# A change to a kernel

A Trainium2 kernel in Tile. Each change is traced through the code before it is run; then its result is given, and at the end why.

## The inputs

From the reference program:

~~~python
D_MODEL = 1024
BATCH = 1
SEQ = 1024
DEPTH = 1
DEC_BATCH = 8
DEC_SEQ = 4
PAST_LEN = 8192
PAGE_SIZE = 128
MLSTM_WIDTH = D_MODEL // 2
MLSTM_HEADS = 4
MLSTM_DH = MLSTM_WIDTH // MLSTM_HEADS
MLSTM_CHUNK = 64
SGU_WIDTH = D_MODEL // 4
SGU_HEADS = 4
SGU_DH = SGU_WIDTH // SGU_HEADS
SGU_CHUNK = 128
POOL_WIDTH = D_MODEL - MLSTM_WIDTH - SGU_WIDTH
POOL_WINDOWS = (2, 4, 8, 16)
POOL_GROUPS = len(POOL_WINDOWS)
POOL_DG = POOL_WIDTH // POOL_GROUPS
POOL_BUF = max(POOL_WINDOWS) - 1
PEER_HEADS = 8
PEER_NKEYS = 128
PEER_EXPERTS = PEER_NKEYS ** 2
PEER_TOPK = 16
PEER_DQ = 256
PEER_DK = PEER_DQ // 2
PEER_BLOCK = 128
ALPHA = (2 * DEPTH) ** 0.25
BETA = (8 * DEPTH) ** -0.25
LN_EPS = 1e-5
IN_COLS = 4 * MLSTM_WIDTH + 2 * MLSTM_HEADS + 2 * SGU_WIDTH + POOL_WIDTH
IN_SPLITS = [int(s) for s in np.cumsum([MLSTM_WIDTH] * 4 + [2 * MLSTM_HEADS] + [SGU_WIDTH] * 2 + [POOL_WIDTH])[:-1]]
kernel_name = 'hymba_mlstm_sgu_pool_peer_deepnorm_step'
~~~

The reference program's inputs, by name, type and shape:

~~~text
x_prompt: float32 [1, 1024, 1024]
x_sample: float32 [8, 4, 1024]
state_mlstm_C: float32 [1, 8, 4, 128, 128]
state_mlstm_n: float32 [1, 8, 4, 128]
state_mlstm_m: float32 [1, 8, 4]
state_pool: float32 [1, 8, 15, 256]
c_prompt: float32 [1, 1024]
c_sample: float32 [8, 1024]
w_ada: float32 [1, 1024, 6144]
b_ada: float32 [1, 6144]
w_in: float32 [1, 1024, 2824]
b_gate: float32 [1, 8]
mh_g: float32 [1, 512]
sgu_g: float32 [1, 256]
sgu_b: float32 [1, 256]
w_s: float32 [1, 4, 128, 128]
b_s: float32 [1, 4, 128]
w_pool: float32 [1, 4, 64, 64]
pool_scale: float32 [1, 256]
w_o: float32 [1, 1024, 1024]
ln1_g: float32 [1, 1024]
ln1_b: float32 [1, 1024]
w_pq: float32 [1, 1024, 2048]
peer_keys: float32 [1, 8, 2, 128, 128]
peer_u: float32 [1, 16384, 1024]
peer_v: float32 [1, 16384, 1024]
ln2_g: float32 [1, 1024]
ln2_b: float32 [1, 1024]
~~~

## The kernel

This version passes the check below. Parts that the changes do not touch are left out, as marked.

~~~python
from contextlib import ExitStack
import concourse.bass as bass
import concourse.tile as tile
from concourse import mybir
from concourse._compat import with_exitstack
F32 = mybir.dt.float32
F16 = mybir.dt.float16
BF16 = mybir.dt.bfloat16
I32 = mybir.dt.int32
U32 = mybir.dt.uint32
U16 = mybir.dt.uint16
AF = mybir.ActivationFunctionType
ALU = mybir.AluOpType
AX = mybir.AxisListType
P = 128
D = 1024
KD = D // P
NT = 8
NS = 32
NB = 8
H = 4
DH = 128
EPS = 1e-5
ALPHA = 2.0 ** 0.25
FAR = 1.0e4
LOW = -3.0e38
BUFS = {"ws": 5, "x": 2, "s": 6, "h": 8, "w": 3, "t": 4, D: 1, D // 2: 2}
LAG = 4
AHEAD = {"g_mixed": 1000, "g_routed": 1000, "g_even": 1000, "g_odd": 1000}
SPLIT = 1
COND = "ada", 0
EARLY = "proj", "gate"
LATE = 0
HOLD = {}
AHEAD_S, AHEAD_U, AHEAD_V, AHEAD_F = 2000, 2000, 2000, 4000
NORM, NORM4, KWA, MHA = 0, 0, 0, 0
PHASES = (
    (None, {"g_main": 1.0, "g_even": 0.7, "g_odd": 0.7, "g_mixed": 0.5, "g_routed": 0.5, "g_gather": 0.7}),
    (("routed", 0), {"g_main": 1.0, "g_even": 0.6, "g_odd": 0.6, "g_mixed": 0.6, "g_routed": 0.6, "g_gather": 0.5}),
    ("build", {"g_gates": 0.7, "g_even": 0.5, "g_odd": 0.5, "g_mixed": 0.5, "g_routed": 0.5, "g_gather": 0.7}),
    ("late", {"g_gather": 0.8}),
)
NROW = 6
MB = 2.78
GATHERED = (0, 1, 6, 7, NT)
DENSE = (2, 3, 4, 5)
PASSES = [0, 1], [2, 3, 4, 5, 6, 7, 8]
FRONT = [0, 1], [2, 3], [4, 5], [6]
BACK = [7, NT],
ND = len(DENSE) * P
TB = 32
BB = 16
NL = 6
PRE = [4 * g + 3 for g in range(32)]
GROUP = 4
SW, SU, SV, SG_, SC = 2.0 ** 8, 2.0 ** 8, 2.0 ** 6, 2.0 ** 12, 0.25
CANDS = [(j, 16 // (j + 1)) for j in range(16)]
NCAND = sum(n for _, n in CANDS)
def _cand_blocks():
    blocks, o, j = [], 0, 0
    while j < 16:
        w = 16 // (j + 1)
        n = 1
        while j + n < 16 and 16 // (j + n + 1) == w:
            n += 1
        blocks.append((j, n, w, o))
        o += n * w
        j += n
    return blocks
@with_exitstack
def kernel_body(ctx: ExitStack, tc: tile.TileContext, A, O):
    nc = tc.nc
    mm, tr = nc.tensor.matmul, nc.tensor.transpose
    V, S = nc.vector, nc.scalar
    small = ctx.enter_context(tc.tile_pool(name="small", bufs=1))
    dram = ctx.enter_context(tc.tile_pool(name="dram", bufs=1, space=bass.MemoryType.DRAM))
    psum = ctx.enter_context(tc.tile_pool(name="psum", bufs=1, space=bass.MemoryType.PSUM))
    class Scope:
        def __init__(self, name, side=None):
            self.cm = tc.tile_pool(name=name, bufs=1, side=side)
            self.pool = self.cm.__enter__()
        def close(self):
            self.cm.__exit__(None, None, None)
        def tile(self, name, shape, dtype=F32, bufs=1, tag=None):
            return self.pool.tile(list(shape), dtype, name=name, tag=tag or name, bufs=bufs)
    cur = {"front": Scope("front"), "proj": Scope("proj"), "rows": Scope("rows", "right")}
    def fin(name, n=D):
        if "fin" in cur:
            return cur["fin"].tile(name, (P, n), F32, BUFS[n], f"fin{n}")
        return xslab(name, (P, n)) if n == D else stream(name, (P, n))
    def run(*parts):
        busy = [0.0, 0.0, 0.0]
        parts = [[0.0, i, g, None] for i, g in enumerate(parts)]
        now = 0.0
        late = False
        while parts:
            if "late" in ready and not late:
                late = True
                now = max(busy)
                for x in parts:
                    x[0] = now if x[2].__name__ == "g_gather" else now + LATE
            p = min(x for x in parts if x[3] is None or x[3] in ready)
            if p[3] is not None:
                p[0], p[3] = max(p[0], now), None
            now = p[0]
            ahead = AHEAD.get(p[2].__name__, 0)
            tc.cur_priority -= ahead
            c = next(p[2], "end")
            tc.cur_priority += ahead
            if c == "end":
                parts.remove(p)
            elif c[0] == "wait":
                p[3] = c[1]
            else:
# ... lines 115 to 120 left out
    def xslab(name, shape=(P, D), dtype=F32):
        return cur["front"].tile(name, shape, dtype, BUFS["x"], "x")
    def slab(name, shape=(P, D), dtype=F32):
        return cur["front"].tile(name, shape, dtype, BUFS["s"], "s")
    def stream(name, shape=(P, D)):
        return cur["front"].tile(name, shape, F32, BUFS["ws"], "ws")
    def half(name, shape=(P, 528), dtype=F32):
        return cur["front"].tile(name, shape, dtype, BUFS["h"], "h")
    W = {}
    def bank(name, shape=(P, 512)):
        return psum.tile(list(shape), F32, name=name, tag="f", bufs=5)
    def keep(name, shape, dtype=F32, bufs=1):
        return small.tile(list(shape), dtype, name=name, tag=name, bufs=bufs)
    def work(name, shape, dtype=F32, bufs=1):
        return cur["front"].tile(name, shape, dtype, bufs)
    def load(name, src, dtype=F32, alloc=None):
        t = (alloc or work)(name, src.shape, dtype)
        nc.sync.dma_start(t, src)
        return t
    ada_d = dram.tile([9, 6 * D], F32, name="ada_d")
    ycat_d = dram.tile([NT + 1, P, KD, P], F32, name="ycat_d")
    G_d = dram.tile([ND // TB, P, P, TB], F32, name="G_d")
    qkvo_d = dram.tile([NT + 1, P, 4, 512], F32, name="qkvo_d")
    sd_d = dram.tile([max(len(PRE), 1), P, ND], F32, name="sd_d")
    xd_d = dram.tile([len(DENSE), P, 2, KD, P], F16, name="xd_d")
    x1_d = dram.tile([NT + 1, P, D], F32, name="x1_d")
    x2_d = dram.tile([NT + 1, P, D], F32, name="x2_d")
# ... lines 148 to 152 left out
    S.activation(ce, cT, AF.Exp, scale=-1.0)
    V.tensor_scalar(ce, ce, 1.0, None, op0=ALU.add)
# ... lines 155 to 157 left out
    GB = keep("GB", [P, 2, KD])
    held = {}
# ... lines 160 to 181 left out
        def by_channel(b):
            pt = bank("ps_adaT", (P, 4, P))
            for j in range(4):
                tr(pt[:, j, :], b[:, j * P:(j + 1) * P], ident)
            return pt
# ... lines 187 to 205 left out
    def load_block(c0, w=512, split=True):
        kk = 2048 // w
        r = [[], []] if split else [[]]
        for i in range(0, KD, kk):
            if not split:
                u = cur["proj"].tile("w", (P, kk, w), F32, BUFS["w"])
# ... lines 212 to 214 left out
            u = cur["proj"].tile("w", (P, 2, kk, w), F16, BUFS["w"])
# ... lines 216 to 225 left out
    def product(out, t, w, cs=None):
        n = NS if t == NT else P
        ps = ((0, 0),) if len(w) == 1 else ((0, 0), (0, 1), (1, 0))
        for i, (a, b) in enumerate(ps):
            for k in range(KD):
                x = X_[t][a][:, k, :n]
                y = w[b][k] if cs is None else w[b][k][:, cs]
                mm(out, lhsT=x if cs is None else y, rhs=y if cs is None else x, start=(i + k == 0),
                   stop=(i == len(ps) - 1 and k == KD - 1))
    C = {}
    def load_consts():
        W["g"] = load("w_g", A["w_g"])
        for nm in ("bgT", "cmask", "cmask_s", "id4", "mhgT", "mneg_s", "keep_s", "bmask_s"):
            C[nm] = load(nm, A[nm])
        ones = C["ones"] = work("ones4", [4, P])
        V.memset(ones, 1.0)
        o1 = C["ones1"] = work("ones1", [P, 1])
        V.memset(o1, 1.0)
        V.memset(Cst, 0.0)
    def load_mix_consts():
        mt = cur["proj"].tile
        C["band"] = load("band", A["band0"], alloc=mt)
        for nm in ("bandp", "band_s", "bandb_s", "psT", "wpool", "wsT", "wsT_s"):
            C[nm] = load(nm, A[nm], alloc=mt)
        for nm in ("sgu_g", "sgu_b"):
            C[nm] = mt(nm, [P, 256])
            nc.sync.dma_start(C[nm], A[nm].to_broadcast([P, 256]))
        for nm, n in (("wsT", P), ("wsT_s", NS)):
            nc.gpsimd.affine_select(out=C[nm], in_=C[nm], pattern=[[0, 4], [1, n]], compare_op=ALU.is_ge, fill=0.0,
                                    base=0, channel_multiplier=-1)
        for nm, n in (("bs", P), ("bs_s", NS)):
            b = C[nm] = mt(nm, [P, 2, n])
            for e in range(2):
                for c in range(2):
                    nc.sync.dma_start(b[64 * e:64 * e + 64, c, :], A[nm][2 * c + e:2 * c + e + 1, :].to_broadcast([64, n]))
# ... lines 261 to 263 left out
    Y_ = {}
    top = {}
    ready = set()
    X_ = {}
    def modulated(t):
        n = NS if t == NT else P
        X = xslab("X", (P, KD, n))
# ... lines 271 to 287 left out
        if SPLIT or t not in PASSES[0]:
            d = cur["proj"].tile(f"X{t if t > 1 else 6 + t}", (P, 2, KD, n), F16)
# ... lines 290 to 297 left out
        V.tensor_scalar(ve, v, eps, None, op0=ALU.add)
        V.tensor_scalar(y.bitcast(I32), ve.bitcast(I32), 1, None, op0=ALU.arith_shift_right)
# ... lines 300 to 305 left out
    def heads(a):
        return a.rearrange("p (h c) -> p h c", h=H)
    def g_proj(t, j, w):
        n = NS if t == NT else P
        f = 1.0 / SW if SPLIT or t not in PASSES[0] else 1.0
        d = half("QKVO"[j]) if t == 0 else cur["proj"].tile("out", (P, 512), F32, 2)
# ... lines 312 to 338 left out
        yield 5.2 if SPLIT or t not in PASSES[0] else 6.9, 0, 0.25 * MB
    gates = work("gates", [P, NT + 1, 8])
    def g_rec(t):
        if t > 0:
            yield from wait(("state", t - 1))
        yield from wait((EARLY[t > 1], t))
        smp = t == NT
        n = NS if smp else P
        nb = NB if smp else 1
        L = n // nb
        if t == 0:
            qT, kT, VT = (held.pop((j, "qkvo")) for j in range(3))
            VT = heads(VT)
# ... lines 352 to 363 left out
        R = work("rows", [4, 6, P], bufs=1)
        ri, lf, rb, ra, rm, t0 = (R[:, i, :n] for i in range(6))
        RT = work("rowsT", [4, 4, P], bufs=1)
# ... lines 367 to 369 left out
        S.activation(t0, t0, AF.Exp, scale=-1.0)
        S.activation(t0, t0, AF.Ln, bias=1.0)
        V.scalar_tensor_tensor(out=lf, in0=lf, scalar=0.0, in1=t0, op0=ALU.min, op1=ALU.subtract)
        yield 1.8, 0.3, 0.5 * MB
        kb = C["keep_s"] if smp else C["ones"]
        V.tensor_tensor_scan(out=rb, data0=kb[:, :n], data1=lf, initial=0.0, op0=ALU.mult, op1=ALU.add)
# ... lines 376 to 395 left out
        V.tensor_tensor(out=seg(RT[:, 2, :n]), in0=mpb, in1=seg(rm), op=ALU.subtract)
        S.activation(RT[:, 2, :n], RT[:, 2, :n], AF.Exp)
        V.tensor_tensor(out=seg(RT[:, 1, :n]), in0=seg(RT[:, 0, :n]), in1=mend.to_broadcast([4, nb, L]), op=ALU.subtract)
        S.activation(RT[:, 1, :n], RT[:, 1, :n], AF.Exp)
        dec = work("dec", [4, nb] if smp else [4, 1], bufs=1) if not smp else work("dec_s", [4, nb])
        V.tensor_tensor(out=dec.unsqueeze(2), in0=mp.unsqueeze(2), in1=mend, op=ALU.subtract)
        S.activation(dec, dec, AF.Exp)
        mn = work("m_s" if smp else "m", [4, nb], bufs=2)
        V.tensor_tensor(out=mn.unsqueeze(2), in0=seg(rb)[:, :, L - 1:L], in1=mend, op=ALU.add)
        m_prev[t + 1] = mn
        dg = work("dg_s" if smp else "dg", [4, 4, nb], bufs=1)
        V.tensor_tensor(out=dg, in0=dec.unsqueeze(1).to_broadcast([4, 4, nb]),
                        in1=C["id4"].unsqueeze(2).to_broadcast([4, 4, nb]), op=ALU.mult)
# ... lines 409 to 417 left out
        TT = work("TT", [P, 4, 4], bufs=2)
# ... lines 419 to 422 left out
        WP = half("WP", (P, H, P))
# ... lines 424 to 437 left out
        KW = half("KW", (P, 512))
# ... lines 439 to 445 left out
        HN = half("HN", (P, H, 132))
# ... lines 447 to 481 left out
        ready.add(("state", t))
        yield from wait(("gate", t))
        if t > 0:
            SG = half("SG")
            nc.sync.dma_start(SG[:n, 0:512], qkvo_d[t, :n, 3, :])
        else:
            SG = held.pop((3, "qkvo"))
        SG = SG[:n, 0:512]
        dn = work("dn", [P, 4], bufs=1)
        V.scalar_tensor_tensor(out=dn[:n], in0=HN[:n, :, 128], scalar=-1.0, in1=TT[:n, 3, :], op0=ALU.mult, op1=ALU.max)
        V.tensor_tensor(out=dn[:n], in0=dn[:n], in1=HN[:n, :, 128], op=ALU.max)
# ... lines 493 to 505 left out
        V.tensor_tensor(out=HN[:n, :, 0:128], in0=HN[:n, :, 0:128], in1=SG.rearrange("p (h d) -> p h d", h=H), op=ALU.mult)
        yield 0, 3.8, 0
        Y = y_tile(t, 0)
# ... lines 509 to 518 left out
    def y_tile(t, h):
        if t == 0:
            if t not in Y_:
                Y_[t] = slab("Y", (P, KD, P))
            return Y_[t][:, 4 * h:4 * h + 4, :]
        return half("YA", (P, 4, P)) if h == 0 else heads(cur["proj"].tile("out", (P, 512), F32, 2))
    def y_done(t, h, Y):
        n = NS if t == NT else P
        if t > 0:
            nc.sync.dma_start(ycat_d[t, :, 4 * h:4 * h + 4, :n], Y[:, :, :n])
        ready.add(("y", t, h))
    def g_mixers(t, wvp, wu):
# ... lines 531 to 538 left out
        yield 5.2 if SPLIT or t not in PASSES[0] else 6.9, 0, 0
        VN = mt("VN", [P, 4, 64])
# ... lines 541 to 558 left out
        US = mt("US", [P, 2, P])
# ... lines 560 to 584 left out
        PL = mt("PL", [P, 2, P])
        S.activation(PL[:, :, :n], pp[:, :, :n], AF.Copy)
        yield 1.0, 0, 0
        Y = y_tile(t, 1)
        pb = bank("pb", (P, 2, P))
        ws = C["wsT_s"] if smp else C["wsT"]
# ... lines 591 to 596 left out
        py = bank("py", (P, 2, P))
# ... lines 598 to 601 left out
        V.tensor_tensor(out=Y[:, 2:4, :n], in0=py[:, :, :n], in1=C["psT"].unsqueeze(2).to_broadcast([P, 2, n]), op=ALU.mult)
        y_done(t, 1, Y)
        yield 0.9, 0.4, 0
    def g_state_s(qT, KW, VT, TT, HN, dg):
# ... lines 606 to 609 left out
        mm(pd, lhsT=C["ones"], rhs=dg.rearrange("p h b -> p (h b)"), start=True, stop=True)
# ... lines 611 to 613 left out
        ns = half("ns_s", (P, H, NB))
        for h in range(H):
            CT = xslab("CT_s", (P, NB, P))
# ... lines 617 to 635 left out
        nq = half("nq_s", (P, H, NS))
        V.tensor_tensor(out=nq.rearrange("p h (b i) -> p h b i", b=NB),
                        in0=qT[:, :, :n].rearrange("p h (b i) -> p h b i", b=NB),
                        in1=nT.unsqueeze(3).to_broadcast([P, H, NB, 4]), op=ALU.mult)
# ... lines 640 to 654 left out
        yield 1.5, 1.5, 0
    def bc_row(name, col, t, alloc=slab, n=D):
        s = alloc(name)
        if t < NT:
            nc.sync.dma_start(s[:, 0:n], ada_d[0:1, col:col + n].to_broadcast([P, n]))
        else:
            for i in range(4):
                nc.sync.dma_start(s[i:NS:4, 0:n], ada_d[1:9, col:col + n])
        return s
    def par_row(name, c):
        s = fin(name, c.stop - c.start)
        nc.sync.dma_start(s, A[name][:, c].to_broadcast([P, c.stop - c.start]))
        return s
# ... lines 668 to 673 left out
    X2 = {}
    def normalize(out, x, mv):
        if NORM and "fin2" not in ready:
            V.scalar_tensor_tensor(out=mv[:, 0:1], in0=mv[:, 0:1], scalar=-1.0, in1=mv[:, 1:2], op0=ALU.mult, op1=ALU.mult)
            S.activation(out, x, AF.Identity, scale=mv[:, 1:2], bias=mv[:, 0:1])
        else:
            V.tensor_scalar(out, x, mv[:, 0:1], mv[:, 1:2], op0=ALU.subtract, op1=ALU.mult)
    def normalize4(out, x, mv):
        if NORM4:
            V.scalar_tensor_tensor(out=mv[:, :, 0], in0=mv[:, :, 0], scalar=-1.0, in1=mv[:, :, 1], op0=ALU.mult, op1=ALU.mult)
        for h in range(H):
            if NORM4:
                S.activation(out[:, h], x[:, h], AF.Identity, scale=mv[:, h, 1:2], bias=mv[:, h, 0:1])
            else:
                V.tensor_scalar(out[:, h], x[:, h], mv[:, h, 0:1], mv[:, h, 1:2], op0=ALU.subtract, op1=ALU.mult)
    def ln_rows(z, n, gb=None):
        st = keep("st", [P, 4, 6], bufs=2)
        mv = keep("mv", [P, 4, 2], bufs=2)
        for e in range(2):
            V.bn_stats(st[:n, e, :], z[:n, e * 512:e * 512 + 512])
        V.bn_aggr(mv[:n, 0, :], st[:n, 0:2, :])
        rstd_of(mv[:, 0:1, :], n, 1)
        if gb:
            V.scalar_tensor_tensor(out=z[:n], in0=z[:n], scalar=mv[:n, 0, 0:1], in1=gb[0][:n], op0=ALU.subtract, op1=ALU.mult)
            V.scalar_tensor_tensor(out=z[:n], in0=z[:n], scalar=mv[:n, 0, 1:2], in1=gb[1][:n], op0=ALU.mult, op1=ALU.add)
        else:
            normalize(z[:n], z[:n], mv[:n, 0])
    def g_mix(ts):
        ns = {t: NS if t == NT else P for t in ts}
        py, z = {}, {}
        for t in ts:
            for h in range(2):
                yield from wait(("y", t, h))
            if t > 0:
                Y_[t] = slab("Y", (P, KD, P))
                nc.sync.dma_start(Y_[t][:, :, :ns[t]], ycat_d[t, :, :, :ns[t]])
        for e in range(2):
            for t in ts:
                py[t, e] = bank("py")
            for k in range(0, KD, 2):
                w = stream("wo", (P, 2, 512))
                nc.sync.dma_start(w, A["w_o"][k * P:(k + 2) * P, e * 512:e * 512 + 512].rearrange("(k p) c -> p k c", p=P))
                for t in ts:
                    for j in range(2):
                        mm(py[t, e][:ns[t]], lhsT=Y_[t][:, k + j, :ns[t]], rhs=w[:, j, :], start=(k + j == 0),
                           stop=(k + j == KD - 1))
                yield 1.72 * len(ts), 0, 0.5 * MB
            for t in ts:
                if t not in z:
                    z[t] = slab("z")
                if t == ts[0] or t == NT:
                    g = bc_row("g1", G1 + e * 512, t, stream, 512)
                V.tensor_mul(z[t][:ns[t], e * 512:e * 512 + 512], py[t, e][:ns[t]], g[:ns[t], 0:512])
        for t in ts:
            Y_.pop(t)
            n = ns[t]
            x = slab("x")
            nc.sync.dma_start(x[:n], A["x_s"] if t == NT else A["x"][t * P:(t + 1) * P, :])
            V.scalar_tensor_tensor(out=z[t][:n], in0=x[:n], scalar=ALPHA, in1=z[t][:n], op0=ALU.mult, op1=ALU.add)
# ... lines 733 to 735 left out
            if t < NT:
                x2T = X2[t] = slab("x2T", (P, KD, P))
                for e in range(2):
                    pt = bank("pt", (P, 4, P))
# ... lines 740 to 746 left out
            elif t < NT:
                x2 = slab("x2")
                for e in range(2):
                    pt = bank("pt", (P, 4, P))
                    for j in range(4):
                        tr(pt[:, j, :], x2T[:, 4 * e + j, :], ident)
                    S.activation(x2[:, e * 512:e * 512 + 512], pt.rearrange("p j c -> p (j c)"), AF.Copy)
                nc.sync.dma_start(x2_d[t], x2)
# ... lines 755 to 759 left out
                nc.sync.dma_start(x2_d[t, :n, :], z[t][:n])
                yield 0, 2.3, 0.5 * MB
            if t == NT:
                x2T = X2[t] = slab("x2T", (P, KD, P))
                for e in range(2):
                    pt = bank("pt", (P, 4, P))
                    for j in range(4):
                        k = 4 * e + j
                        tr(pt[:, j, :n], z[t][:n, k * P:(k + 1) * P], ident[:n, :n])
                    S.activation(x2T[:, 4 * e:4 * e + 4, :n], pt[:, :, :n], AF.Copy)
                yield 1.8, 0, 0
    def g_route(ts, early=False):
        ns = {t: NS if t == NT else P for t in ts}
        m = len(ts)
        for t in ts:
            top[t] = (work("TV", [P, 16, 16], F32, BUFS["t"]), work("TI", [P, 16, 16], U16, BUFS["t"]), keep("rt", [P, 2, 8, 16], bufs=6))
        for h in range(8):
            kt = work("keys", [P, 2, P], bufs=2)
            nc.sync.dma_start(kt, A["keysT"][:, 2 * h:2 * h + 2, :])
            sb = [bank("ps", (P, 2, 2, P)) for _ in range((m + 1) // 2)]
            for p in range(2):
                c = 2 * h + p
                w = stream("wpq", (P, KD, P))
                nc.sync.dma_start(w, A["w_pq"][c])
                pq = bank("pqr", (P, 2, P))
                for i, t in enumerate(ts):
                    for k in range(KD):
                        mm(pq[:, i, :ns[t]], lhsT=w[:, k, :], rhs=X2[t][:, k, :ns[t]], start=(k == 0), stop=(k == KD - 1))
                qc = work("qc", (P, 2, P), F32, 2)
                for i, t in enumerate(ts):
                    if i and ns[t] == P:
                        continue
                    j = i + 1
                    while j < m and ns[ts[j]] == ns[t]:
                        j += 1
                    S.activation(qc[:, i:j, :ns[t]], pq[:, i:j, :ns[t]], AF.Copy)
                for i, t in enumerate(ts):
                    mm(sb[i // 2][:ns[t], i % 2, p, :], lhsT=qc[:, i, :ns[t]], rhs=kt[:, p, :], start=True, stop=True)
                yield 1.95 * m, 0, 0.58 * MB
            for i, t in enumerate(ts):
                n = ns[t]
                TV, TI, rt = top[t]
                sc = work("scores", [P, 2, P], F32, 2)
                S.activation(sc[:n], sb[i // 2][:n, i % 2], AF.Copy)
                for p in range(2):
                    c = 2 * h + p
                    v = sc[:n, p, :]
                    V.max(TV[:n, c, 0:8], v)
                    V.max_index(TI[:n, c, 0:8], TV[:n, c, 0:8], v)
                    V.match_replace(out=v, in_to_replace=TV[:n, c, 0:8], in_values=v, imm_value=LOW)
                    V.max(TV[:n, c, 8:16], v)
                    V.max_index(TI[:n, c, 8:16], TV[:n, c, 8:16], v)
                yield 0, 2.0, 0
                if early and h % 4 == 3:
                    yield from g_select(t, n, h - 3, 4)
        ready.add(("scored", ts[0]))
    def g_choice(ts, early=False):
        for t in ts:
            n = NS if t == NT else P
            if not early:
                for h in range(0, 8, 4):
                    yield from g_select(t, n, h, 4)
            G = top[t][2][:, 1]
            S.activation(G[:n], G[:n], AF.Exp)
            sm = work("sm", [P, 8])
            V.tensor_reduce(out=sm[:n], in_=G[:n], axis=AX.X, op=ALU.add)
            V.reciprocal(sm[:n], sm[:n])
            V.tensor_tensor(out=G[:n], in0=G[:n], in1=sm[:n].unsqueeze(2).to_broadcast([n, 8, 16]), op=ALU.mult)
            ready.add(("routed", t))
            yield 0, 0.5, 0
    def g_select(t, n, h0, nh):
        TV, TI, rt = top[t]
        a0, a1 = 2 * h0, 2 * (h0 + nh)
        CA = work("CA", [P, 4, NCAND])[:n]
# ... lines 834 to 843 left out
        TF = work("TF", [P, 8, 16], F16)[:n]
        DI = work("DI", [P, 8, 16], F16)[:n]
        V.tensor_copy(TF, TI[:n, a0:a1])
        V.tensor_copy(DI[:, :, 0:1], TF[:, :, 0:1])
        V.tensor_tensor(out=DI[:, :, 1:16], in0=TF[:, :, 1:16], in1=TF[:, :, 0:15], op=ALU.subtract)
        PR = slab("PR", (P, 8, 16, 16), F16)[:n]
        S.activation(PR, DI.unsqueeze(3).to_broadcast([n, 8, 16, 16]), AF.Copy)
        yield 0, 1.7, 0
        PV = work("PV", [P, 4, 16])[:n]
        PI = work("PI", [P, 4, 16], U32)[:n]
# ... lines 854 to 861 left out
        IF, G = rt[:n, 0, h0:h0 + nh], rt[:n, 1, h0:h0 + nh]
        V.tensor_tensor(out=G, in0=PV, in1=PV[:, :, 0:1].to_broadcast([n, nh, 16]), op=ALU.subtract)
        PF = work("PF", [P, 2, 4, 16], F16)[:n]
        WK = slab("WK", (P, 2, 4, 16, 16), F16)[:n]
        GE, OF = WK[:, 0], WK[:, 1]
        steps = lambda e: rank[:n, e].unsqueeze(1).to_broadcast([n, nh, 16, 16])
        over = lambda a: a.unsqueeze(2).to_broadcast([n, nh, 16, 16])
        def total(X):
            for k in (8, 4, 2, 1):
                V.tensor_add(X[:, :, 0:k, :], X[:, :, 0:k, :], X[:, :, k:2 * k, :])
        V.tensor_copy(PF[:, 0], PI)
        V.tensor_tensor(out=GE, in0=over(PF[:, 0]), in1=steps(0), op=ALU.is_ge)
        V.tensor_tensor(out=OF, in0=GE, in1=steps(1), op=ALU.mult)
        V.tensor_tensor(out=PR[:, 0:8:2], in0=PR[:, 0:8:2], in1=GE, op=ALU.mult)
        total(OF)
        yield 0, 2.8, 0
        V.tensor_tensor(out=PF[:, 1], in0=PF[:, 0], in1=OF[:, :, 0, :], op=ALU.subtract)
        V.tensor_tensor(out=GE, in0=over(PF[:, 1]), in1=steps(2), op=ALU.is_ge)
        V.tensor_tensor(out=PR[:, 1:8:2], in0=PR[:, 1:8:2], in1=GE, op=ALU.mult)
        total(PR)
        V.scalar_tensor_tensor(out=IF, in0=PR[:, 0:8:2, 0, :], scalar=float(P), in1=PR[:, 1:8:2, 0, :], op0=ALU.mult,
                               op1=ALU.add)
# ... lines 884 to 890 left out
        S.activation(t, t, AF.Abs, scale=32.0)
        S.activation(u, u, AF.Abs)
        V.tensor_add(t, t, u)
        V.tensor_reduce(out=scale[:, 0:1], in_=t, axis=AX.X, op=ALU.max)
        e = scale[:, 0:1].bitcast(I32)
        V.tensor_scalar(e, e, 0x7F800000, None, op0=ALU.bitwise_and)
# ... lines 897 to 903 left out
    def g_x_split(i, t):
        x2T = X2[t]
        d = slab("xs", (P, 2, KD, P), F16)
        S.activation(d[:, 0], x2T, AF.Copy, scale=scale[:, 0:1])
        V.scalar_tensor_tensor(out=d[:, 1], in0=x2T, scalar=scale[:, 0:1], in1=d[:, 0], op0=ALU.mult, op1=ALU.subtract)
        nc.sync.dma_start(xd_d[i], d)
        ready.add(("split", t))
        yield 0, 1.2, 0.5 * MB
    def g_weights(i, t):
        sc = cur["build"]
        if "rep" not in C:
            C["rep"] = sc.tile("rep", [P, P, BB], F16)
            V.tensor_copy(C["rep"], iota16.unsqueeze(2).to_broadcast([P, P, BB]))
        IF, G = (top[t][2][:, e].rearrange("p h j -> p (h j)") for e in range(2))
# ... lines 918 to 920 left out
        ix = sc.tile("ix", [P, 2, P], I32)
# ... lines 922 to 924 left out
        fx = sc.tile("fx", [P, 4, P], F16, 2)
        fl = sc.tile("fl", [P, P], F32, 2)
        V.tensor_copy(fx[:, 0:2, :], ix)
        V.tensor_scalar(fx[:, 2, :], pt[:, 1, :], SG_, None, op0=ALU.mult)
        V.scalar_tensor_tensor(out=fx[:, 3, :], in0=pt[:, 1, :], scalar=SG_, in1=fx[:, 2, :], op0=ALU.mult,
                               op1=ALU.subtract)
        V.tensor_copy(fl, fx[:, 3, :])
        yield 0.4, 1.0, 0
        for b in range(P // BB):
            ab = sc.tile("ab", [P, 3, P, BB], F16, 2)
# ... lines 935 to 942 left out
            if b * BB % TB == 0:
                gs = [sc.tile("gs", [P, 64, TB], F32, 2) for _ in range(2)]
# ... lines 945 to 956 left out
    def scores(ps, us, xd):
        m = 0
        for a, b in ((0, 0), (0, 1), (1, 0)):
            for k in range(KD):
                mm(ps, lhsT=us[a][:, k, :], rhs=xd[:, :, b, k, :], start=(m == 0), stop=(m == 23))
                m += 1
    def g_pre():
        yield from wait("build")
        for t in DENSE:
            yield from wait(("split", t))
        cur["xd"] = Scope("xd", "right")
        xd = cur["xd"].tile("xd", [P, len(DENSE), 2, KD, P], F16)
# ... lines 969 to 984 left out
    def g_dense(sc):
        nch = P
        npair = GROUP // 2
        U, US, GL, PS, COEF, VR, VS, ACC, PO = ({} for _ in range(9))
        xd = C["xd"]
        for i in range(len(DENSE)):
            ACC[i] = sc.tile(f"acc{i}", [P, D])
        def ld_g(q):
            if q < nch // 4:
                w = GL[q] = sc.tile("g8", [P, ND // TB, 4, TB], F32, 2)
                nc.sync.dma_start(w, G_d[:, :, 4 * q:4 * q + 4, :].rearrange("b p c t -> p b c t"))
        todo = [n for n in range(nch) if n not in PRE]
        def ld_u(i):
            if i < len(todo):
                n = todo[i]
                U[n] = sc.tile("u", [P, KD, P], F32, 2)
                nc.sync.dma_start(U[n], A["peer_uT"][n])
        def sp_u(i):
            if i < len(todo):
                n = todo[i]
                u = U.pop(n)
                us = US[n] = sc.tile("us", [P, 2, KD, P], F16, 2)
                S.activation(us[:, 0], u, AF.Copy, scale=SU)
                V.scalar_tensor_tensor(out=us[:, 1], in0=u, scalar=SU, in1=us[:, 0], op0=ALU.mult, op1=ALU.subtract)
        pv3 = A["peer_v"].rearrange("(a b) d -> a b d", b=P)
        def ld_v(x):
            if x < 2 * npair * (nch // GROUP):
                g, e, q = x // (2 * npair), x // npair % 2, x % npair
                VR[x] = sc.tile("v", [P, 2, 512], F32, 2)
                c0 = g * GROUP + 2 * q
                nc.sync.dma_start(VR[x], pv3[:, c0:c0 + 2, e * 512:e * 512 + 512])
        def sp_v(x):
            if x in VR:
                v = VR.pop(x)
                vs = VS[x] = sc.tile("vs", [P, 2, 2, 512], F16, 2 * npair)
                S.activation(vs[:, 0], v, AF.Copy, scale=SV)
                V.scalar_tensor_tensor(out=vs[:, 1], in0=v, scalar=SV, in1=vs[:, 0], op0=ALU.mult, op1=ALU.subtract)
        def ld_s(n):
            if n in PRE:
                PS[n] = sc.tile("act", [P, ND], F32, 3)
                nc.sync.dma_start(PS[n], sd_d[PRE.index(n)])
        def mm_s(n):
            us = US.pop(n)
            PS[n] = bank("psd", (P, len(DENSE), P))
            scores(PS[n], (us[:, 0], us[:, 1]), xd)
        def coef(n):
# ... lines 1031 to 1033 left out
            else:
                ps = ps.rearrange("p i t -> p (i t)")
                t = sc.tile("act", [P, ND], F32, 3)
# ... lines 1037 to 1040 left out
            if n % 2 == 0:
                COEF[n // 2] = sc.tile("coef", [P, 2, 2, ND], F16, 2 * npair)
# ... lines 1043 to 1045 left out
        def out(g, e, i):
            po = PO[g, e, i] = bank("po")
            m = 0
            for c in range(GROUP):
                d = COEF[(g * GROUP + c) // 2][:, c % 2]
                vs = VS[(2 * g + e) * npair + c // 2]
                for a, b in ((0, 0), (0, 1), (1, 0)):
                    mm(po, lhsT=d[:, a, i * P:(i + 1) * P], rhs=vs[:, b, c % 2, :], start=(m == 0), stop=(m == 3 * GROUP - 1))
                    m += 1
        def acc(g, e, i):
            po = PO.pop((g, e, i))
            a = ACC[i][:, e * 512:e * 512 + 512]
            if g == 0:
                V.tensor_scalar(a, po, scale[:, 3:4], None, op0=ALU.mult)
            else:
                V.scalar_tensor_tensor(out=a, in0=po, scalar=scale[:, 3:4], in1=a, op0=ALU.mult, op1=ALU.add)
        def ready_end():
            for i, t in enumerate(DENSE):
                E[i] = cur["fin"].tile(f"e{i}", (P, D))
                nc.sync.dma_start(E[i], x1_d[t])
                yield
            for i in range(len(DENSE)):
                alpha_x1(E[i], P)
                yield
        def end(i):
            z = ACC[i]
            V.tensor_mul(z, z, R["g2"])
            V.tensor_add(z, z, E[i])
            ln_rows(z, P, (R["ln2_g"], R["ln2_b"]))
            nc.sync.dma_start(O["y_p"][DENSE[i] * P:(DENSE[i] + 1) * P, :], z)
        E = {}
# ... lines 1077 to 1093 left out
        last = None
        for j, op in enumerate(ops):
# ... lines 1096 to 1115 left out
            if j > len(ops) - 60 and j % 3 == 0:
                next(more, None)
            last = op
            if op[0] == "o":
                yield 2.58, 0.66, 0
            elif op[1] in PRE:
                yield 0, 2.9, 3.0
            else:
                yield 5.15, 1.77 + 2.2, 3.7
        acc(*last[1:])
        end(last[3])
        yield 0, 5, 0
    fold = load("fold", A["fold"], alloc=keep)
    it32 = half("iota128", (P, P))
    nc.sync.dma_start(it32, A["iota128"])
    iota16 = keep("iota16", [P, P], F16)
    V.tensor_copy(iota16, it32)
    delta = keep("delta", [P, 32, 32], BF16)
    nc.gpsimd.memset(delta, 0.0)
    nc.gpsimd.affine_select(out=delta, in_=delta, pattern=[[1, 32], [-1, 32]], compare_op=ALU.not_equal, fill=1.0, base=0,
                            channel_multiplier=0)
    coef = {}
    def gather(table, idx):
        s = cur["rows"].tile("row", (P, D), F32, NROW)
        nc.gpsimd.indirect_dma_start(out=s[:], out_offset=None, in_=A[table],
                                     in_offset=bass.IndirectOffsetOnAxis(ap=idx, axis=0))
        return s
    def u_items(t):
        smp = t == NT
        n = NS if smp else P
        IF, G = (top[t][2][:, e].rearrange("p h j -> p (h j)") for e in range(2))
        x2 = cur["rows"].tile("x2u", [P, D])
        ii = keep("ii", [P, P], I32, bufs=2)
        sv = keep("sv", [P, P], bufs=2)
        if smp:
            fr = keep("fr", [P, NS])
            for q in range(4):
                nc.sync.dma_start(x2[32 * q:32 * q + 32, :], x2_d[t, :NS, :])
# ... lines 1154 to 1157 left out
        def step(k):
            if not smp and k % 16 == 0:
                V.tensor_copy(ii[:, k:k + 16], IF[:, k:k + 16])
            s = gather("peer_u", ii[:, k:k + 1])
            def use():
                V.scalar_tensor_tensor(out=s, in0=s, scalar=1.0, in1=x2, op0=ALU.mult, op1=ALU.mult,
                                       accum_out=sv[:, k:k + 1])
            return use
        for k in range(NS if smp else P):
            yield lambda k=k: step(k)
        def finish():
            if smp:
                s2 = keep("s2", [NS, P])
                for q in range(4):
                    nc.sync.dma_start(s2[:, 32 * q:32 * q + 32], sv[32 * q:32 * q + 32, :NS])
                a = s2
            else:
                a = sv
            S.activation(a[:n], a[:n], AF.Gelu)
            V.tensor_mul(a[:n], a[:n], G[:n])
            pt = psum.tile([P, 2, P], F32, name="ptc", tag="g", bufs=1)
            tr(pt[:, 0, :n], a[:n], ident[:n, :n])
            tr(pt[:, 1, :n], IF[:n], ident[:n, :n])
            cT_ = keep("cT_", [P, P], bufs=2)
            iT = keep("iT", [P, P], I32, bufs=2)
            V.tensor_copy(cT_[:, :n], pt[:, 0, :n])
            V.tensor_copy(iT[:, :n], pt[:, 1, :n])
            coef[t] = (cT_, iT)
        yield finish
    def v_items(t):
        smp = t == NT
        cT_, iT = coef[t]
        pv = [psum.tile([P, 512], F32, name=f"acc{e}", tag=f"acc{e}", bufs=1) for e in range(2)]
        nj = 8 if smp else 32
        hold = {}
        for j in range(nj):
            for q in range(4):
                def step(j=j, q=q):
                    if j % 2 == 0 and q == 0:
                        ce_ = hold["c"] = cur["rows"].tile("cexp", [P, 2, 4, 32], F32, 2)
                        if smp:
                            cv = cT_[:, 4 * j:4 * j + 8].rearrange("p (j q) -> p j q", q=4)
                            dv = delta[:, 4 * j:4 * j + 8, :].rearrange("p (j q) c -> p j q c", q=4)
                        else:
                            cv = cT_.rearrange("p (q j) -> p j q", q=4)[:, j:j + 2, :]
                            dv = delta[:, j:j + 2, :].unsqueeze(2).to_broadcast([P, 2, 4, 32])
                        V.tensor_tensor(out=ce_, in0=cv.unsqueeze(3).to_broadcast([P, 2, 4, 32]), in1=dv, op=ALU.mult)
                    tok = 4 * j + q if smp else 32 * q + j
                    hold[q % 2] = gather("peer_v", iT[:, tok:tok + 1]), hold["c"][:, j % 2, q, :]
                    if q % 2 == 0:
                        return lambda: None
                    rows = hold[0], hold[1]
                    def add(b, e):
                        g = 32 * (q - 1 + b ^ 2 * e)
                        s, l = rows[b]
                        return mm(pv[e][g:g + 32, :], lhsT=l, rhs=s[:, e * 512:e * 512 + 512], start=(j == 0),
                                  stop=(j == nj - 1), skip_group_check=True)
                    def use():
                        first = add(1, 0)
                        with tc.issue_after(first.ins):
                            add(1, 1)
                            add(0, 0)
                            add(0, 1)
                    return use
                yield step
        def finish():
            src = pv
            if smp:
                src = []
                f = cur["rows"].tile("row", (P, D), F32, NROW)
                fs = [f[:, 0:512], f[:, 512:1024]]
                for e in range(2):
                    (S.activation(fs[e], pv[e], AF.Copy) if e else V.tensor_copy(fs[e], pv[e]))
                yield 0, 1.2, 0
                for e in range(2):
                    b = bank("pfold")
                    mm(b[:NS], lhsT=fold, rhs=fs[e], start=True, stop=True)
                    src.append(b)
                yield 1.8, 0, 0
            if R:
                yield from g_finish(t, NS if smp else P, src)
            else:
                finish_tile(t, NS if smp else P, src)
        yield finish
    R = {}
    def load_rows():
        for nm in ("g2", "ln1_g", "ln1_b", "ln2_g", "ln2_b"):
            R[nm] = cur["fin"].tile("r_" + nm, (P, D))
            nc.sync.dma_start(R[nm], (ada_d[0:1, G2:G2 + D] if nm == "g2" else A[nm]).to_broadcast([P, D]))
    def alpha_x1(x, n):
        V.scalar_tensor_tensor(out=x[:n], in0=x[:n], scalar=ALPHA, in1=R["ln1_g"][:n], op0=ALU.mult, op1=ALU.mult)
        V.scalar_tensor_tensor(out=x[:n], in0=R["ln1_b"][:n], scalar=ALPHA, in1=x[:n], op0=ALU.mult, op1=ALU.add)
    ahead = {}
    def g_ahead(t):
        n = NS if t == NT else P
        x = cur["fin"].tile("x1f", (P, D))
        nc.sync.dma_start(x[:n], x1_d[t, :n, :])
        ahead[t] = x, bc_row("g2s", G2, t, lambda nm: cur["fin"].tile(nm, (P, D))) if t == NT else R["g2"]
        yield
        yield
        alpha_x1(x, n)
        yield
    def g_finish(t, n, src):
        x, g2 = ahead.pop(t)
        z = cur["rows"].tile("row", (P, D), F32, NROW)
# ... lines 1263 to 1276 left out
    def sums_to(z, src):
        S.activation(z[:, 0:512], src[0], AF.Copy)
        for e in range(2):
            S.activation(z[64 * e:64 * e + 64, 512:1024], src[1][64 - 64 * e:128 - 64 * e], AF.Copy)
    def finish_tile(t, n, src):
        z = cur["rows"].tile("row", (P, D), F32, NROW)
# ... lines 1283 to 1306 left out
    def g_main():
        yield from g_ada(0)
        load_consts()
        for ts in PASSES:
            yield from g_first(ts)
        cur["proj"].close()
        cur["build"] = Scope("build")
        ready.add("build")
        for t in DENSE:
            yield from wait(("weights", t))
        yield from wait("chosen")
        yield from wait("pre")
        for t in (NT - 1, NT):
            yield from wait(("y", t, 0))
        flush(0)
        cur["build"].close()
        cur["front"].close()
        cur["dense"] = Scope("dense")
        cur["fin"] = Scope("fin")
        cur["front"] = Scope("late")
        ready.add("late")
        BUFS["ws"] = 2
        BUFS["s"] = 5
        BUFS["t"] = 2
        dense = g_dense(cur["dense"])
        while "last" not in ready:
            yield next(dense)
        flush(0)
        cur["front"].close()
        cur["fin"].close()
        cur["fin"] = Scope("fin2")
        load_rows()
        yield from dense
    def g_first(ts):
        split = SPLIT or ts is not PASSES[0]
        w = load_block(0, split=split)
        if ts is PASSES[0]:
# ... lines 1344 to 1357 left out
    def g_even():
        for t in range(0, NT + 1, 2):
            yield from g_rec(t)
    def g_odd():
        for t in range(1, NT, 2):
            yield from g_rec(t)
    def g_gates():
        yield from wait("build")
        for i, t in enumerate(DENSE):
            yield from wait(("routed", t))
            yield from g_weights(i, t)
            ready.add(("weights", t))
    def g_cond():
        yield from wait(COND)
        yield from g_ada(1)
        yield from g_ada(2)
        yield from g_scale()
    def g_mixed():
        yield from wait(("ada", 2))
        before = None
        for ts in FRONT:
            if before:
                yield from wait(("routing", before[0]))
            yield from g_mix(ts)
            ready.add(("mixed", ts[0]))
            before = ts
        yield from wait("late")
        for ts in BACK:
            yield from g_mix(ts)
            ready.add(("mixed", ts[0]))
            yield from wait(("routed", ts[-1]))
    def g_routed():
        for ts in FRONT + BACK:
            yield from wait(("mixed", ts[0]))
            ready.add(("routing", ts[0]))
            yield from g_route(ts, early=(ts[0] == 0))
    def g_chosen():
        for ts in list(FRONT) + list(BACK):
            yield from wait(("scored", ts[0]))
            yield from g_choice(ts, early=(ts[0] == 0))
            if ts == FRONT[-1]:
                ready.add("chosen")
        ready.add("last")
    pend = []
    def sooner(ahead, f):
        tc.cur_priority -= ahead
        r = f()
        tc.cur_priority += ahead
        return r
    def flush(n):
        while len(pend) > n:
            sooner(*pend.pop(0))
    def g_gather():
        todo = list(GATHERED)
        t = us = vs = None
        nu = nv = iu = iv = 0
        soon = iter(())
        done = []
        while todo or us or vs or done:
            if us is None and todo and (todo[0], 0) in ready and len(done) < 2:
                t = todo.pop(0)
# ... lines 1419 to 1452 left out
            else:
                yield from wait(need or (todo[0], 0))
                continue
            flush(LAG)
            yield c
    run(g_main(), g_even(), g_odd(), g_gates(), g_pre(), g_cond(), g_mixed(), g_routed(), g_chosen(), g_gather())
    for nm in ("fin", "dense", "xd", "rows"):
        cur[nm].close()
def wait(key):
    yield "wait", key
_OUTS = {
    "y_p": (1024, 1024), "y_s": (32, 1024), "C_p": (128, 4, 129), "m_p": (4, 1), "pool_p": (15, 256),
# ... lines 1465 to 1467 left out
def _arrays(np, i):
# ... lines 1469 to 1490 left out
    ws = np.asarray(i["w_s"][0])
# ... lines 1492 to 1497 left out
    a["bs"], a["bs_s"] = f(bs), f(np.tile(bs[:, :4], (1, NB)))
# ... lines 1499 to 1526 left out
    a["mneg_s"] = f(np.tile(np.where(first, LOW, 0.0), (4, 1)))
    a["keep_s"] = f(np.tile(np.where(first, 0.0, 1.0), (4, 1)))
# ... lines 1529 to 1534 left out
def kernel(**inputs):
# ... lines 1536 to 1540 left out
    A = {k: nc.dram_tensor(f"in_{k}", v.shape, F32, kind="ExternalInput").ap() for k, v in arrays.items()}
    O = {k: nc.dram_tensor(f"out_{k}", s, F32, kind="ExternalOutput").ap() for k, s in _OUTS.items()}
# ... lines 1543 to 1557 left out
~~~

## The check

Each version is built for the chip and then run in the instruction-level simulator with its race detector on. The run must end, and the outputs must be finite and agree with the reference within bounds. A version can fail by a data race, a semaphore race, a deadlock, NaN or inf, wrong values, a read of memory that it has not written, or a refusal by the build. The simulator fills memory that was never written with NaN and refuses most reads of bytes that still belong to an earlier tile. Tile gives a tile its slot at its first write; tiles of one tag take their slots in the order in which the code first writes them, while other ready work may be reordered; a deadlock over slots is found when the kernel is built.

## Change 1, to the kernel above

~~~diff
--- before.py
+++ after.py
@@ -38,15 +38,14 @@
     (None, {"g_main": 1.0, "g_even": 0.7, "g_odd": 0.7, "g_mixed": 0.5, "g_routed": 0.5, "g_gather": 0.7}),
     (("routed", 0), {"g_main": 1.0, "g_even": 0.6, "g_odd": 0.6, "g_mixed": 0.6, "g_routed": 0.6, "g_gather": 0.5}),
     ("build", {"g_gates": 0.7, "g_even": 0.5, "g_odd": 0.5, "g_mixed": 0.5, "g_routed": 0.5, "g_gather": 0.7}),
-    ("late", {"g_gather": 0.8}),
+    ("dense", {"g_gather": 0.8}),
 )
 NROW = 6
 MB = 2.78
-GATHERED = (0, 1, 6, 7, NT)
-DENSE = (2, 3, 4, 5)
+GATHERED = (0, 1, 2, 3, NT)
+DENSE = (4, 5, 6, 7)
 PASSES = [0, 1], [2, 3, 4, 5, 6, 7, 8]
-FRONT = [0, 1], [2, 3], [4, 5], [6]
-BACK = [7, NT],
+GROUPS = [0, 1], [2, 3], [4, 5], [6, 7, NT]
 ND = len(DENSE) * P
 TB = 32
 BB = 16
@@ -92,10 +91,10 @@
         busy = [0.0, 0.0, 0.0]
         parts = [[0.0, i, g, None] for i, g in enumerate(parts)]
         now = 0.0
-        late = False
+        dense = False
         while parts:
-            if "late" in ready and not late:
-                late = True
+            if "dense" in ready and not dense:
+                dense = True
                 now = max(busy)
                 for x in parts:
                     x[0] = now if x[2].__name__ == "g_gather" else now + LATE
@@ -237,10 +236,9 @@
         W["g"] = load("w_g", A["w_g"])
         for nm in ("bgT", "cmask", "cmask_s", "id4", "mhgT", "mneg_s", "keep_s", "bmask_s"):
             C[nm] = load(nm, A[nm])
-        ones = C["ones"] = work("ones4", [4, P])
-        V.memset(ones, 1.0)
         o1 = C["ones1"] = work("ones1", [P, 1])
         V.memset(o1, 1.0)
+        C["ones"] = o1[0:4].to_broadcast([4, P])
         V.memset(Cst, 0.0)
     def load_mix_consts():
         mt = cur["proj"].tile
@@ -771,8 +769,9 @@
     def g_route(ts, early=False):
         ns = {t: NS if t == NT else P for t in ts}
         m = len(ts)
+        nq = sum(ns.values())
         for t in ts:
-            top[t] = (work("TV", [P, 16, 16], F32, BUFS["t"]), work("TI", [P, 16, 16], U16, BUFS["t"]), keep("rt", [P, 2, 8, 16], bufs=6))
+            top[t] = (work("TV", [P, 16, 16], F32, BUFS["t"]), work("TI", [P, 16, 16], U16, BUFS["t"]), keep("rt", [P, 2, 8, 16], bufs=8))
         for h in range(8):
             kt = work("keys", [P, 2, P], bufs=2)
             nc.sync.dma_start(kt, A["keysT"][:, 2 * h:2 * h + 2, :])
@@ -781,20 +780,15 @@
                 c = 2 * h + p
                 w = stream("wpq", (P, KD, P))
                 nc.sync.dma_start(w, A["w_pq"][c])
-                pq = bank("pqr", (P, 2, P))
+                pq = bank("pqr", (P, 2 * P + NS))
                 for i, t in enumerate(ts):
                     for k in range(KD):
-                        mm(pq[:, i, :ns[t]], lhsT=w[:, k, :], rhs=X2[t][:, k, :ns[t]], start=(k == 0), stop=(k == KD - 1))
-                qc = work("qc", (P, 2, P), F32, 2)
+                        mm(pq[:, i * P:i * P + ns[t]], lhsT=w[:, k, :], rhs=X2[t][:, k, :ns[t]], start=(k == 0),
+                           stop=(k == KD - 1))
+                qc = work("qc", (P, 2 * P + NS), F32, 2)
+                S.activation(qc[:, :nq], pq[:, :nq], AF.Copy)
                 for i, t in enumerate(ts):
-                    if i and ns[t] == P:
-                        continue
-                    j = i + 1
-                    while j < m and ns[ts[j]] == ns[t]:
-                        j += 1
-                    S.activation(qc[:, i:j, :ns[t]], pq[:, i:j, :ns[t]], AF.Copy)
-                for i, t in enumerate(ts):
-                    mm(sb[i // 2][:ns[t], i % 2, p, :], lhsT=qc[:, i, :ns[t]], rhs=kt[:, p, :], start=True, stop=True)
+                    mm(sb[i // 2][:ns[t], i % 2, p, :], lhsT=qc[:, i * P:i * P + ns[t]], rhs=kt[:, p, :], start=True, stop=True)
                 yield 1.95 * m, 0, 0.58 * MB
             for i, t in enumerate(ts):
                 n = ns[t]
@@ -1130,9 +1124,9 @@
     nc.sync.dma_start(it32, A["iota128"])
     iota16 = keep("iota16", [P, P], F16)
     V.tensor_copy(iota16, it32)
-    delta = keep("delta", [P, 32, 32], BF16)
+    delta = keep("delta", [P, 8, 64], BF16)
     nc.gpsimd.memset(delta, 0.0)
-    nc.gpsimd.affine_select(out=delta, in_=delta, pattern=[[1, 32], [-1, 32]], compare_op=ALU.not_equal, fill=1.0, base=0,
+    nc.gpsimd.affine_select(out=delta, in_=delta, pattern=[[1, 8], [-1, 64]], compare_op=ALU.not_equal, fill=1.0, base=32,
                             channel_multiplier=0)
     coef = {}
     def gather(table, idx):
@@ -1167,7 +1161,7 @@
             yield lambda k=k: step(k)
         def finish():
             if smp:
-                s2 = keep("s2", [NS, P])
+                s2 = keep("cT_", [P, P], bufs=2)[:NS]
                 for q in range(4):
                     nc.sync.dma_start(s2[:, 32 * q:32 * q + 32], sv[32 * q:32 * q + 32, :NS])
                 a = s2
@@ -1197,10 +1191,10 @@
                         ce_ = hold["c"] = cur["rows"].tile("cexp", [P, 2, 4, 32], F32, 2)
                         if smp:
                             cv = cT_[:, 4 * j:4 * j + 8].rearrange("p (j q) -> p j q", q=4)
-                            dv = delta[:, 4 * j:4 * j + 8, :].rearrange("p (j q) c -> p j q c", q=4)
+                            dv = delta[:, :, 32 - 4 * j:64 - 4 * j].rearrange("p (j q) c -> p j q c", q=4)
                         else:
                             cv = cT_.rearrange("p (q j) -> p j q", q=4)[:, j:j + 2, :]
-                            dv = delta[:, j:j + 2, :].unsqueeze(2).to_broadcast([P, 2, 4, 32])
+                            dv = delta[:, 0:2, 32 - j:64 - j].unsqueeze(2).to_broadcast([P, 2, 4, 32])
                         V.tensor_tensor(out=ce_, in0=cv.unsqueeze(3).to_broadcast([P, 2, 4, 32]), in1=dv, op=ALU.mult)
                     tok = 4 * j + q if smp else 32 * q + j
                     hold[q % 2] = gather("peer_v", iT[:, tok:tok + 1]), hold["c"][:, j % 2, q, :]
@@ -1321,19 +1315,9 @@
         flush(0)
         cur["build"].close()
         cur["front"].close()
+        ready.add("dense")
         cur["dense"] = Scope("dense")
-        cur["fin"] = Scope("fin")
-        cur["front"] = Scope("late")
-        ready.add("late")
-        BUFS["ws"] = 2
-        BUFS["s"] = 5
-        BUFS["t"] = 2
         dense = g_dense(cur["dense"])
-        while "last" not in ready:
-            yield next(dense)
-        flush(0)
-        cur["front"].close()
-        cur["fin"].close()
         cur["fin"] = Scope("fin2")
         load_rows()
         yield from dense
@@ -1375,29 +1359,22 @@
     def g_mixed():
         yield from wait(("ada", 2))
         before = None
-        for ts in FRONT:
+        for ts in GROUPS:
             if before:
                 yield from wait(("routing", before[0]))
             yield from g_mix(ts)
             ready.add(("mixed", ts[0]))
             before = ts
-        yield from wait("late")
-        for ts in BACK:
-            yield from g_mix(ts)
-            ready.add(("mixed", ts[0]))
-            yield from wait(("routed", ts[-1]))
     def g_routed():
-        for ts in FRONT + BACK:
+        for ts in GROUPS:
             yield from wait(("mixed", ts[0]))
             ready.add(("routing", ts[0]))
             yield from g_route(ts, early=(ts[0] == 0))
     def g_chosen():
-        for ts in list(FRONT) + list(BACK):
+        for ts in GROUPS:
             yield from wait(("scored", ts[0]))
             yield from g_choice(ts, early=(ts[0] == 0))
-            if ts == FRONT[-1]:
-                ready.add("chosen")
-        ready.add("last")
+        ready.add("chosen")
     pend = []
     def sooner(ahead, f):
         tc.cur_priority -= ahead
~~~

### Trace

1. The diff, hunk by hunk.
- PHASES key "late" becomes "dense".
- `GATHERED = (0, 1, 2, 3, NT)`, `DENSE = (4, 5, 6, 7)`; `GROUPS` ends in [6, 7, NT].
- `run` renames the flag.
- `C["ones"]` becomes a step-0 view of `ones1[0:4]`, shape [4, 128].
- `g_route`: `rt` bufs 8; `pq` and `qc` become (128, 288); one Copy of `nq` columns.
- `delta` becomes [P, 8, 64] with `base=32`.
- `s2` moves to tag "cT_", bufs 2.
- `dv` slices slide along the last axis.
- `g_main` drops scopes "fin" and "late" and the lowered BUFS.
- `g_mixed`, `g_routed`, `g_chosen` loop over `GROUPS`; "chosen" comes after the last group.

2. Is `C["ones"]` legal and written? `V.memset(o1, 1.0)` writes all 128 partitions before the view is formed. Two readers are printed. The scan reads `data0=kb[:, :n]` on VectorE, partitions 0 to 3, the same start as `lf`, so the quadrant hang does not arise. The other is `mm(pd, lhsT=C["ones"], ...)`: a float32 stationary operand [4, 128] with column step 0. The Trainium skill does not say whether TensorE accepts a step-0 stationary operand. The values, if accepted, are all 1.0. A refusal is possible and stays open.

3. `pq` size and accumulation. 288 floats are 1152 bytes, inside a 2 KiB bank. For [6, 7, 8]: columns 0:128, 128:256, 256:288, `nq` = 288. For pairs `nq` = 256, all written. The three groups run one after another, each `start=(k == 0)` to `stop`. The Trainium skill, PSUM — Partial Sum Buffer, states that a first matmul clears the bits of the bank and not the data, so finished columns survive. `qc[:, i*P:i*P+ns[t]]` reads only copied columns. Sound.

4. PSUM tag "f" (5 slots) with m = 3. `g_route` holds `sb` = 2 banks. `sb[0]` is first written after `pq` of p = 0 is read. At p = 1 the live set is `sb[0]`, `sb[1]`, `pq`: 3 banks. `sb[1][:32, 0]` is written and `sb[2 // 2][:n, 0]` is read. `g_mix` of three tiles creates `py[t, e]` three at a time, read after the k loop. Could both overlap? `g_mix([6,7,8])` starts after ("routing", 4), so it runs beside `g_route([4,5])`, which has m = 2: one `sb` plus `pq`. That gives 3 + 2 = 5. The total reaches the limit, but the `pq` tiles free themselves through a Copy that needs only a `qc` slot.

5. Tags TV and TI, `BUFS["t"]` = 4. `g_route([6,7,8])` needs 3 slots; `top[4]` and `top[5]` hold 2 until `g_select` in `g_choice([4,5])` has read them. TV for tile 6 is first written at h = 0, tile 7 next, making 4 live. Tile 8 is the fifth and needs `top[4]` released, which needs `g_select(4, ...)` twice. That work takes `slab("PR")` and `slab("WK")`, so the question passes to tag "s".

6. Tag "s", 6 slots, in `g_mix([6,7,8])`. Written in order: Y6, Y7, Y8, all read by matmuls through e = 1. At the end of e = 0, `z[6]`, `z[7]`, `z[8]` are first written by `V.tensor_mul`. At that point Y6, Y7, Y8, z6, z7, z8 must all be live: the Y tiles are read again in e = 1, and the z tiles are read only after e = 1. That is all 6 slots. The e = 1 matmuls need only banks and `ws` slots, so a late z write does not block them directly, but `py[t, 0]` stays held until its `z` has a slot.

7. What else holds "s" at that moment? `X2[4]` and `X2[5]` are `slab("x2T")`, read by `g_route([4,5])` until h = 7 and by `g_x_split`, since 4 and 5 are DENSE. `g_mix([6,7,8])` begins at ("routing", 4), when that routing has just started. Live: X2[4], X2[5], Y6, Y7, Y8 = 5. z6 takes the sixth. z7 needs X2[4] released, so `g_route([4,5])` must finish, or a Y tile released, so its e = 1 matmuls must finish.

8. Can it finish? While z7 and z8 lack slots, `py[7,0]` and `py[8,0]` hold 2 banks. The code then writes `py[6,1]`, `py[7,1]`, `py[8,1]`, 3 more in tag order: 5 of 5. Their readers are the e = 1 `tensor_mul` lines, and those for 7 and 8 need z7, z8. `py[6,1]` can free through z6 only after its k loop, which uses `wo` tiles shared with tiles 7 and 8. The interleaving decides it: `g_mix` yields 1.72·3 per trip over 8 trips, about 41 units; `g_route([4,5])` yields 16 × 3.9 = 62 units of TensorE time plus VectorE trips. Both carry the same weight, so if they start together, e = 0 of `g_mix` ends about a third into the routing. Routing banks `pqr` and `ps` written after that point queue behind the `py[·,1]` tiles in tag order. A routing `sb` already live (written at p = 0, finished at p = 1) takes one bank. Then `py[7,0]`, `py[8,0]`, `sb`, `py[6,1]`, `py[7,1]` fill 5, and `py[8,1]` or the next `pq` finds none. `sb` needs `pq`; `py[6,1]` needs four `wo` trips with routing `pq` tiles between them. The cycle: `pq` needs a bank, banks need z7, z7 needs X2[4] or a Y tile, X2[4] needs later `pq`, and a Y tile needs the e = 1 banks. The clock lines of `run` (115 to 120) are left out, so the exact interleaving is not shown.

9. Does the earlier code contradict the count? With pairs: X2 ×2, Y ×2, z ×2 = 6, exactly `BUFS["s"]`. The constant fits pairs; the triple asks for 2 + 3 + 3 = 8.

10. `delta`. The select value is 32 + a − c; the fill of 1.0 lands where it is zero, c = 32 + a, at most 39. Non-sample slice at j: c − (32 − j) = j + a. For j = 0 the ones sit at 0, 1; for j = 30 the slice is 2:34, ones at 30, 31. Sample slice at j = 6: 8:40, ones at 24 + a, up to 31. This matches the old rows 4j + a.

11. `s2` on tag "cT_". For the sample tile `s2` and `cT_` are both live, 2 of 2, so the `cT_` of tile 3 must be released by its `v_items`. `cT_` of NT is written after `s2` is read by the transpose. `s2` takes one slot and the new `cT_` needs tile 3's slot or the freed `s2` slot, depending on allocation. The ordering lies in `g_gather`, which is left out.

12. Removed block. "front" now closes after "chosen", which follows all routing, and after ("weights", 7). `fin` before "fin2" falls to `stream`, adding load on "ws". The key "last" is no longer set, and its printed reader is removed. Extra space is 2 KiB for `rt` and 256 bytes for `qc`, against 1 KiB saved on `delta`, 512 bytes on `ones4` and 512 on `s2`; the total cannot be formed.

13. Weighing. `delta`, `pq` and `qc` close. The step-0 stationary operand is an open chance of refusal. The strongest finding is steps 7 to 9: the triple group needs 8 slabs of 6 while routing of [4, 5] runs, and the stalled z writes hold the banks that routing needs. The build should find a slot deadlock.

Verdict before the run: it deadlocks (chance of passing: 25 in 100).

### Result

The version deadlocked.

~~~text
DeadlockException: Deadlock detected!
Tile up_10157 (needed by I-10158, InstDMACopy from kernel.py::968) is waiting for a slot of tag 'x' of pool 'front' (bufs=2); all of that tag's slots are held by up_10002, up_9890.
Tile PF_9233 (needed by I-9235, InstTensorCopy from kernel.py::866) is waiting for a slot of tag 'PF' (without tag= or offset=, a tile's tag is its name) of pool 'front' (bufs=1); all of that tag's slots are held by PF_9082.
Tile DI_9344 (needed by I-9346, InstTensorCopy from kernel.py::841) is waiting for a slot of tag 'DI' (without tag= or offset=, a tile's tag is its name) of pool 'front' (bufs=1); all of that tag's slots are held by DI_9154.
Tile PI_9359 (needed by I-9362, InstMaxIndex from kernel.py::851) is waiting for a slot of tag 'PI' (without tag= or offset=, a tile's tag is its name) of pool 'front' (bufs=1); all of that tag's slots are held by PI_9178.
Tile sc_9372 (needed by I-9375, InstMatchReplace from kernel.py::852) is waiting for a slot of tag 'sc' (without tag= or offset=, a tile's tag is its name) of pool 'front' (bufs=2); all of that tag's slots are held by sc_9360, sc_9366.
Tile WK_9083 (needed by I-9085, InstTensorTensor from kernel.py::867) is waiting for a slot of tag 's' of pool 'front' (bufs=6); all of that tag's slots are held by PR_8930, Y_8644, Y_8646, Y_8970, x2T_7879, x2T_8000.
Tile keys_9605 (needed by I-9606, InstDMACopy from kernel.py::777) is waiting for a slot of tag 'keys' (without tag= or offset=, a tile's tag is its name) of pool 'front' (bufs=2); all of that tag's slots are held by keys_9243, keys_9448.
Tile wo_9440 (needed by I-9441, InstDMACopy from kernel.py::713) is waiting for a slot of tag 'ws' of pool 'front' (bufs=5); all of that tag's slots are held by g1_9270, g1_9276, wo_9285, wo_9350, wpq_9312.
Tile py_9283 (needed by I-9289, InstMatmult from kernel.py::716) is waiting for a slot of tag 'f' of pool 'psum' (bufs=5); all of that tag's slots are held by ps_9245, py_8972, py_8973, py_8974, py_9282.
[cut]
~~~

## Trying a fix

Steps 7 to 9 found it: x2T_7879, x2T_8000 and three Y tiles fill five of tag s, and PR_8930 takes the sixth slot, where step 7 put z6. WK_9083 waits; py_8972 to py_8974, py_9282 and ps_9245 hold all five banks.

~~~diff
--- before.py
+++ after.py
@@ -1230,4 +1230,7 @@
                 yield 1.8, 0, 0
             if R:
+                if t not in ahead:
+                    for _ in g_ahead(t):
+                        pass
                 yield from g_finish(t, NS if smp else P, src)
             else:
@@ -1362,5 +1365,5 @@
         for ts in GROUPS:
             if before:
-                yield from wait(("routing", before[0]))
+                yield from wait(("routed", before[-1]) if len(ts) > 2 else ("routing", before[0]))
             yield from g_mix(ts)
             ready.add(("mixed", ts[0]))
~~~

With the triple written after the choice of [4, 5], X2[4], X2[5], PR and WK release without it; three Y and three z tiles then fit six slots. The delay moves `load_rows` against the gather, so `R` may be filled before `ahead[t]` exists; `finish` now supplies that entry. Left-out lines of the gather, the space total and the step-0 operand stay as risks. Chance of passing: 60 in 100.

The patched version passed the check.

The run confirms that the deadlock is gone; the patched version was not run on a chip. The patch cures the fault by giving up the overlap of the triple's `g_mix` with the routing of [4, 5] and with the choices of [2, 3] and [4, 5]. More slots in `BUFS["s"]` are another place, with space unknown. The `ahead` hunk guesses at left-out callers of `g_ahead`; no printed run tests either hunk alone. The `ahead` lines run only after `load_rows`, which follows "chosen", so it is the new wait that breaks the cycle, and the `ahead` hunk is not proven needed.

## Why change 1 failed

The rule comes from the check: a tile gets its slot at its first write, in code order within its tag. When a tag is full, a generator that holds one of its slots while it needs a second can drain only if some other holder can leave. Here the Y tiles wait for banks for e = 1, the x2T tiles wait for banks for the rest of the routing, and the z tiles that would free the e = 0 banks come after WK_9083 in code order. In the earlier kernel no group exceeded two tiles, so two Y and two x2T left room for both PR and WK.

On a chip. The build stops while the instructions are being ordered, so no program exists and nothing reaches a chip.

The trace in hindsight. The forecast of a deadlock was right. Steps 6 to 8 decided it by finding tag "s" and the banks overloaded by the triple, but they missed the `PR` and `WK` tiles of `g_select`. Step 5 names these only for the choice of [4, 5]. By the numbering, PR_8930 comes from the choice of [2, 3]: keys_9243 shows the routing of [4, 5] still unfinished, and `g_choice` of [4, 5] waits for its end.

Step 4, "That gives 3 + 2 = 5", counts the `py` tiles of one e only: a fourth `py`, likely of e = 1, took a bank beside the three held ones, as step 8 foresaw.

Step 7, "z6 takes the sixth": PR has that slot.

Step 8, "hold 2 banks": likely 3, since no z has a slot; the `py` that waits is likely `py[7,1]`. This step rested on left-out lines of `run`.

Step 9, "= 6, exactly" and "asks for 2 + 3 + 3 = 8", leaves out PR and WK. Before any z has a slot, x2T, Y, PR and WK already make 6 for pairs, which can then drain, and 7 for the triple.

Step 11, "both live, 2 of 2", is false: the transpose into `pt` is the last reader of `s2`, and `cT_` is first written from `pt` after it, so `cT_` can take the slot that `s2` leaves and does not require tile 3's slot.

The patched version keeps the step-0 `lhsT` (step 2) and `s2` on "cT_" (step 11); build and simulator accept both.

To carry over. When a change enlarges a group of tiles processed together, count the slots of each shared tag across every generator running at that moment, including ones that hold one slot while asking for a second. Then follow any tile left without a slot to the PSUM banks it keeps from being released.
